# A change to a kernel

A Trainium2 kernel in raw Bass. Each change is traced through the code before it is run; then its result is given, and at the end why.

## The inputs

From the reference program:

~~~python
D_MODEL = 1024
BATCH = 1
SEQ = 512
DEPTH = 2
GRID_W = 64
D_GROUP = 256
N_GROUPS = 4
D_MIX = N_GROUPS * D_GROUP
HEAD_DIM = 64
CONV_A_WIDTH = 31
CONV_B_WIDTH = 3
SWA_Q_HEADS = D_GROUP // HEAD_DIM
SWA_KV_HEADS = 2
SWA_WINDOW = 128
SWA_BLOCK = 128
NA_HEADS = D_GROUP // HEAD_DIM
NA_KH_MAX = 8
NA_KW = 16
ROPE_THETA = 10000.0
EPS = 1e-6
NEG_INF = -1e30
SPLIT_SIZES = (
    D_GROUP, D_GROUP, D_GROUP,
    D_GROUP, D_GROUP, D_GROUP, D_GROUP,
    SWA_Q_HEADS * HEAD_DIM, SWA_KV_HEADS * HEAD_DIM,
    SWA_KV_HEADS * HEAD_DIM, D_GROUP,
    NA_HEADS * HEAD_DIM, NA_HEADS * HEAD_DIM,
    NA_HEADS * HEAD_DIM, D_GROUP,
)
D_IN = sum(SPLIT_SIZES)
POOL_GROUPS = 4
POOL_GROUP_DIM = D_MODEL // 16
POOL_WIDTH = POOL_GROUPS * POOL_GROUP_DIM
POOL_WINDOWS = (2, 4, 8, 16)
MLA_HEADS = 8
MLA_NOPE_DIM = D_MODEL // 16
MLA_ROPE_DIM = D_MODEL // 32
MLA_V_DIM = D_MODEL // 16
MLA_Q_RANK = 3 * D_MODEL // 8
MLA_KV_RANK = D_MODEL // 4
Q_BLOCK = 128
LRU_HEADS = 4
def setup_inputs(seed=0):
    out = dict(first_inputs(seed))
    for name, value in second_inputs(seed + 1).items():
        if name != "x":
            out[name + "_2"] = value
    return out
def setup_inputs(seed=0):
    import zlib
    import numpy as np
    out = dict(_drawn_inputs(seed))
    spreads = {}
    factors = {'conv_a_b': 4.096,
     'ln_a_g': 3.239,
     'ln_a_b': 8.0,
     'swa_sink': 8.0,
     'na_rpb': 8.0,
     'g_q_2': 8.0,
     'g_kv_2': 6.788,
     'b_lru_a_2': 48.336,
     'b_lru_x_2': 23.309,
     'b_gate_2': 8.0}
    for name, (base, spread) in spreads.items():
        noise = np.random.default_rng([zlib.crc32(name.encode()), seed]).standard_normal(out[name].shape)
        drawn = base * np.exp(spread * noise) if base else spread * noise
        out[name] = __import__('jax').numpy.asarray(drawn.astype(out[name].dtype))
    for name, factor in factors.items():
        out[name] = (out[name] * factor).astype(out[name].dtype)
    return out
~~~

## The kernel

This version passes the check below. Parts that the changes do not touch are left out, as marked.

~~~python
from contextlib import ExitStack
import numpy as np
import concourse.bass as bass
from concourse import mybir
F32 = mybir.dt.float32
F32R = mybir.dt.float32r
ALU = mybir.AluOpType
ACT = mybir.ActivationFunctionType
P = 128
S = 512
D = 1024
KT = D // P
DEPTH = 2
# ... lines 14 to 24 left out
EARLY = 3
# ... lines 26 to 39 left out
GAINS = {"b1": (0, KT), "b2": (2 * KT, 3 * KT), "between": 4 * KT, "last": 5 * KT}
# ... lines 41 to 43 left out
        self.sem, self.start, self.at_, off = sem, start, {}, 0
        for seg, reps, names in segments:
# ... lines 46 to 51 left out
    def at(self, l, name, seg="", i=0):
        k, step = self.at_[seg, name]
        return l * self.total + i * step + (self.start + k)
# ... lines 55 to 58 left out
        self.sem, self.n, self.recent = sem, 0, []
# ... lines 60 to 66 left out
    def event(self, count, l, name, seg="", i=0):
# ... lines 68 to 71 left out
B1_CHUNKS = [n for u in B1_UNITS for n in (("av" + u[1], "au" + u[1]) if u in ("a0", "a1") else (u + "0", u + "1"))]
# ... lines 73 to 114 left out
def _build(nc, dram, ctx):
# ... lines 116 to 123 left out
    Y = two("Y", [P, KT, S])
    W_hi = sb("W_hi", [P, SLOTS, 2048], F32R)
    before = ExitStack()
# ... lines 127 to 130 left out
    TMP = sb("TMP", [P, 2, S])
    ident = sb("ident", [P, P])
    ones = sb("ones", [P, P])
    PR = sb("PR", [P, 2, S])
# ... lines 135 to 141 left out
    PARF = sb("PARF", [P, 6 * KT])
    banks = [ctx.enter_context(nc.psum_tensor(f"bank{i}", [P, S], F32)) for i in range(8)]
    G, SC, TB, OB, NB = banks[0:2], banks[2:4], banks[4:6], banks[6], banks[7]
    w_raw = [sem(f"w_raw{n}") for n in range(SLOTS)]
    w_hi = sem("w_hi")
    w_lo = sem("w_lo")
# ... lines 148 to 162 left out
    b1 = Block()
    b1.done = Count(sem("proj_done1"), 1, [("", 1, B1_CHUNKS)])
    split_names = b1_splits()
    b1.hi = Count(sem("split_hi1"), 0, [("", 1, split_names)])
    b1.lo = Count(sem("split_lo1"), 0, [("", 1, b1_splits(True))])
    b1.pre = Count(sem("pre1"), 0, [("", 1, [n for n in split_names if n[0] in "my"
                                              or n in ("cq0", "cq1", "ck0")])])
    freed = [c for c in B1_CHUNKS if c[:2] not in ("dq", "dk", "dv", "bc") and c != "ck1"]
    b1.free = Count(sem("proj_free1"), 1, [("", 1, freed)])
    b1.aux = Count(sem("act_aux1"), 0, [("", 1, ["av0", "av1", "dz0", "dz1", "bc0", "bc1", "cz0", "cz1", "bz0", "bz1",
                                                 "ln0", "ln1", "az0", "az1"])])
    steps = [str(i) for i in range(2 * STEPS)]
    b1.sc = Count(sem("scores1"), 0, [("", 1, steps)])
    b1.red = Count(sem("rowmax1"), 0, [("", 1, steps)])
    b1.ex = Count(sem("exp1"), 0, [("", 1, steps)])
    b1.pn = Count(sem("probs1"), 0, [("", 1, steps)])
    b1.tr = Count(sem("transposed1"), 0, [("", 1, steps)])
    b1.pv = Count(sem("attended1"), 1, [("", 1, steps)])
    norms1 = ["n", "mean", "var"]
    b1.acc = Count(sem("norm_acc1"), 0, [("", 1, norms1)])
    b1.ss = Count(sem("norm_sum1"), 0, [("", 1, norms1)])
    b1.ms = Count(sem("norm_mean1"), 0, [("", 1, ["n"])])
    b1.rt = Count(sem("norm_root1"), 0, [("", 1, ["n", "var"])])
    b1.dg = Count(sem("norm_diag1"), 0, [("", 1, ["n", "var"])])
    b1.bc = Count(sem("norm_spread1"), 0, [("", 1, ["n", "var"])])
    b1.vt = Count(sem("values_rows1"), 0, [("", 1, ["0", "1", "c"])])
    b1.vd = Count(sem("values_done1"), 0, [("", 1, ["0", "1", "c"])])
    b1.layer = Count(sem("layer1"), 1, [("", 1, ["end"])])
    b2 = Block()
# ... lines 192 to 201 left out
    b2.done = Count(sem("proj_done2"), 1, [("", 1, lats + pools[:2]), ("h0", 1, pair_chunks),
                                            ("h1", 1, last_pair(pair_chunks)), ("mid", 1, late + gates),
                                            ("m", 3, gates), ("out", 1, outs), ("f0", 1, ups),
                                            ("f", 3, downs + ups), ("f3", 1, downs)])
# ... lines 206 to 213 left out
    b2.hi = Count(sem("split_hi2"), 0, sp)
    b2.lo = Count(sem("split_lo2"), 0, sp)
    qnames = [f"q{jj}{a}" for jj in range(2) for a in range(2)]
    b2.pre = Count(sem("pre2"), 0, [("", 1, ["l3", "l4", "kr"]),
                                     ("h0", 1, qnames[:2] + ["uc0"] + qnames[2:] + ["uc1"]), ("h1", 1, qnames),
                                     ("mid", 1, mid),
                                     ("m", 3, ["b0", "b1"]), ("m3", 1, ["b0", "b1"]),
                                     ("f0", 1, ups), ("f", 3, ups), ("f3", 1, [f"x{n}" for n in range(KT)])])
    heads_free = [f"{n}{jj}{s}" for jj in range(2) for n, s in
                  (("q", 0), ("q", 1), ("g", 0), ("g", 1), ("g", 2), ("g", 3))]
    b2.free = Count(sem("proj_free2"), 1, [("", 1, ["kv0", "kv1", "kr"] + pools[:2]), ("h0", 1, heads_free),
                                            ("h1", 1, last_pair(heads_free)),
                                            ("mid", 1, late + gates), ("m", 3, gates), ("out", 1, outs),
                                            ("f", 3, downs), ("f3", 1, downs)])
    b2.aux = Count(sem("act_aux2"), 2, [("h0", 1, [c for c in pair_chunks if c[0] == "g"]),
                                         ("h1", 1, [c for c in pair_chunks if c[0] == "g" and c not in late]),
                                         ("mid", 1, ["ra0", "rx0", "lt0", "la0", "sq0",
                                                     "ra1", "rx1", "lt1", "la1", "sq1"] + late + ["rt0", "rt1"] + gates),
                                         ("m", 3, gates), ("f0", 1, ups), ("f", 3, ups)])
    ps = [f"{jj}{s}" for jj in range(2) for s in range(4)]
    b2.sc = Count(sem("scores2"), 0, [("h0", 1, ps), ("h1", 1, ps)])
    b2.red = Count(sem("rowmax2"), 1, [("h0", 1, ps), ("h1", 1, ps)])
    b2.ex = Count(sem("exp2"), 0, [("h0", 1, ps), ("h1", 1, ps)])
    b2.pn = Count(sem("probs2"), 0, [("h0", 1, ps), ("h1", 1, ps)])
    b2.tr = Count(sem("transposed2"), 0, [("h0", 1, ps), ("h1", 1, ps)])
    b2.pv = Count(sem("attended2"), 1, [("h0", 1, ps), ("h1", 1, ps)])
    b2.sm = Count(sem("small2"), 0, [("", 1, ["a0", "x0", "a1", "x1", "p0", "p1"])])
    b2.br = Count(sem("branches2"), 1, [("m", 3, ["0", "1"]), ("m3", 1, ["0", "1"])])
    b2.brf = Count(sem("merged2"), 2, [("m", 3, ["0", "1"]), ("m3", 1, ["0", "1"])])
    pairs2 = ["0", "1"]
    b2.vt = Count(sem("values_rows2"), 0, [("h0", 1, pairs2), ("h1", 1, pairs2)])
    b2.vd = Count(sem("values_done2"), 0, [("h0", 1, pairs2), ("h1", 1, pairs2)])
    b2.lru = Count(sem("lru_ready2"), 0, [("", 1, ["c0", "c1"])])
    norms2 = ["n", "kv", "q", "e"]
    b2.acc = Count(sem("norm_acc2"), 0, [("", 1, norms2)])
    b2.ss = Count(sem("norm_sum2"), 0, [("", 1, norms2)])
    b2.ms = Count(sem("norm_mean2"), 0, [("", 1, ["n", "kv", "q"])])
    b2.rt = Count(sem("norm_root2"), 0, [("", 1, ["n", "kv", "q"])])
    b2.dg = Count(sem("norm_diag2"), 0, [("", 1, norms2)])
    b2.bc = Count(sem("norm_spread2"), 0, [("", 1, norms2)])
    b2.layer = Count(sem("layer2"), 1, [("", 1, ["end"])])
    bf = Block()
    bf.ss, bf.ms, bf.rt = (Count(sem(f"norm_{n}F"), 0, [("", 1, ["n"])]) for n in ("sum", "mean", "root"))
    bf.dg, bf.bc = (Count(sem(f"norm_{n}F"), 0, [("", 1, ["between", "n"])]) for n in ("diag", "spread"))
# ... lines 258 to 308 left out
    ACC2, ACCG = PR[:, 0, :], PR[:, 1, :]
# ... lines 310 to 318 left out
    def unit(b, l, k):
        return l * (U1 if b == 1 else U2) + (k if b == 1 else DEPTH * U1 + k)
# ... lines 321 to 328 left out
    def low_at(n, half=False):
        return 2 * n + (1 if half else 2)
    def raw_of(slot):
        return W_raw[:, slot, :]
    def consumed(n):
        if n < DEPTH * U1:
            l, k = divmod(n, U1)
            return b1.done.sem, b1.done.at(l, B1_CHUNKS[2 * k + 1])
# ... lines 337 to 380 left out
    def _(pool):
        nc.gpsimd.memset(ones[:], 1.0).then_inc(start, 1)
        n = 0
        for first, times in [(c.sem, c.start) for c in COUNTS if c.start]:
            for _ in range(times):
# ... lines 386 to 390 left out
                pool.sem_inc(first, 1)
        def low_part(n, s):
            pool.wait_ge(w_hi, n + 1)
            for k, part in enumerate(used(n)):
                ins = nc.gpsimd.tensor_tensor(W[1][:, s, part], W_raw[:, s, part],
                                              W[0][:, s, part].bitcast(F32), ALU.subtract)
                if k in (3, len(used(n)) - 1):
                    ins.then_inc(w_lo, 1)
        for n in range(EARLY):
# ... lines 400 to 407 left out
        for n in range(EARLY, UNITS):
# ... lines 409 to 411 left out
    def three(pe, out, pairs, skip=False, begun=False, more=False):
        n = len(pairs)
        for k, (lhs, rhs) in enumerate(pairs):
            for a, b in ((0, 0), (0, 1), (1, 0)):
                mm = pe.matmul(out, lhs[a], rhs[b], start=(not begun and k == 0 and a == 0 and b == 0),
                               stop=(not more and k == n - 1 and a == 1), skip_group_check=skip or begun or more)
        return mm
    def tiles(src):
        return lambda p, k: src[p][:, k, :]
    def chunk_pairs(s, c, src, kts=range(KT), at=0):
        return [([w_tile(p, s, at + k, c * P, P) for p in range(2)],
                 [src[p][:, kt, :] for p in range(2)]) for k, kt in enumerate(kts)]
    def by_tiles(pe, slot, src, ready, between={}, out=G):
        last = [None, None]
        for kt in range(KT):
            if kt in between:
                between[kt]()
            ready(kt)
            for c in range(2):
                for a, b in ((0, 0), (0, 1), (1, 0)):
                    last[c] = pe.matmul(out[c][:, :], w_tile(a, slot, kt, c * P, P), src[b][:, kt, :],
# ... lines 433 to 435 left out
    def pe_sums(pe, b, l, name, accs, ready=None):
        count, at = ready or (b.acc, l)
        pe.wait_ge(count.sem, count.at(at, name))
        for n, acc in enumerate(accs):
            for t in range(4):
                mm = pe.matmul(NB[:, 4 * n + t:4 * n + t + 1], acc[:, t * P:(t + 1) * P], ones[:, 0:1],
                               start=True, stop=True, skip_group_check=True)
        mm.then_inc(b.ss.sem, 1)
    def pe_spread(pe, b, l, name, diagonal=TMP[:, 0, :], bank=NB):
        pe.wait_ge(b.dg.sem, b.dg.at(l, name))
        for t in range(4):
            mm = pe.matmul(bank[:, t * P:(t + 1) * P], ones[:, :], diagonal[:, t * P:(t + 1) * P],
                           start=True, stop=True, skip_group_check=True)
        mm.then_inc(b.bc.sem, 1)
    def pe_transposes(pe, reach, probs=PR):
        for n in range(max(reach[0][1], reach[1][1])):
            for q in range(2):
                if reach[q][0] <= n < reach[q][1]:
                    mm = pe.transpose(TB[n // 2][:, (n % 2) * 256 + q * P:(n % 2) * 256 + (q + 1) * P],
                                      probs[:, q, n * P:(n + 1) * P], ident[:, :])
        return mm
    def pe_attend(pe, reach, values, probs):
        blocks = [(n, [q for q in range(2) if reach[q][0] <= n < reach[q][1]])
                  for n in range(max(reach[0][1], reach[1][1]))]
        blocks.sort(key=lambda block: -len(block[1]))
        for k, (n, qs) in enumerate(blocks):
            lo, hi = qs[0] * P, (qs[-1] + 1) * P
            for a, b in ((0, 0), (0, 1), (1, 0)):
                mm = pe.matmul(OB[:, lo:hi], values(a, n), probs[b][:, n, lo:hi], start=(k == 0 and a == 0 and b == 0),
# ... lines 465 to 471 stand in the diff
    def b1_keys(i):
        return ((0, 1, 2), (1, 2, 3))[i % 2]
    def b1_reach(i):
        return (((0, 2), (0, 3)), ((0, 3), (1, 3)))[i % 2]
    def b2_reach(s):
# ... lines 477 to 504 left out
    def _(pe):
        pe.wait_ge(start, 1)
        def begin_unit(b, l, k):
            n = unit(b, l, k)
            if n >= EARLY:
                pe.wait_ge(w_lo, low_at(n - EARLY))
        def by_halves(out, b, l, k, pairs):
            n = unit(b, l, k) - EARLY
            pe.wait_ge(w_lo, low_at(n, True))
            three(pe, out[:, :], pairs[:4], more=True)
            pe.wait_ge(w_lo, low_at(n))
            return three(pe, out[:, :], pairs[4:], begun=True)
        def early_tile(n, kt):
            if n < EARLY:
                pe.wait_ge(w_tiles, KT * n + kt + 1)
        for l in range(DEPTH):
            RAW, NORMED = operands(l)
            def free_bank(n):
                if n < 2:
# ... lines 524 to 530 stand in the diff
                    pe.wait_ge(b1.free.sem, b1.free.at(l, name))
                else:
                    reader = b1.aux if ("", name) in b1.aux.at_ else b1.lo
                    pe.wait_ge(reader.sem, reader.at(l, "cv" if name == "ck1" else name))
            def chunk(name):
                n = B1_CHUNKS.index(name)
# ... lines 537 to 541 left out
                if name in ("o00", "o01"):
                    pairs = chunk_pairs(slot_of(1, l, k), c, RAW)
                    three(pe, out[:, :], pairs[2:LAST_Y] + pairs[LAST_Y + 1:], more=True)
                    if c:
                        three(pe, out[:, :], pairs[:2], begun=True, more=True)
                    return
                elif name[0] == "o":
                    mm = three(pe, out[:, :], chunk_pairs(slot_of(1, l, k), c, RAW))
                else:
                    mm = three(pe, out[:, :], chunk_pairs(slot_of(1, l, k), c, RAW if name in ("av1", "au1") else NORMED))
                mm.then_inc(b1.done.sem, 1)
            def part(name, first, last):
                n = B1_CHUNKS.index(name)
                k, c = divmod(n, 2)
                if first == 0:
# ... lines 557 to 559 left out
                pairs = chunk_pairs(slot_of(1, l, k), c, NORMED)[first:last]
                mm = three(pe, b1_bank(name)[:, :], pairs, begun=first > 0, more=last < KT)
                if last == KT:
                    mm.then_inc(b1.done.sem, 1)
            def scores(i):
                if i in (0, STEPS):
                    pe.wait_ge(b1.lo.sem, b1.lo.at(l, "dk1" if i == 0 else "ck1"))
# ... lines 567 to 570 left out
                for q in range(2):
# ... lines 572 to 574 left out
                    mm = three(pe, SC[q][:, lo:hi], [([AQ[p][r, tq, qb:qb + P] for p in range(2)],
                                                         [AK[p][r, h // 2, at + lo:at + hi] for p in range(2)])])
                mm.then_inc(b1.sc.sem, 1)
            def values(c):
# ... lines 579 to 581 left out
                for t in range(4):
                    mm = pe.transpose(NB[:, t * P:(t + 1) * P], VT[:, c, HD + t * P:HD + (t + 1) * P], ident[:, :])
                mm.then_inc(b1.vd.sem, 1)
            def banded_values():
                pe.wait_ge(b1.vt.sem, b1.vt.at(l, "c"))
                pe.wait_ge(b1.lo.sem, b1.lo.at(l, f"pt{STEPS - 1}a"))
                for t in range(4):
                    mm = pe.transpose(TB[1][:, t * P:(t + 1) * P], PRE[:, 1, t * P:(t + 1) * P], ident[:, :])
                mm.then_inc(b1.vd.sem, 1)
            def transposes(i):
                pe.wait_ge(b1.pn.sem, b1.pn.at(l, str(i)))
                if i < STEPS:
# ... lines 594 to 596 left out
                    for n, (q, lo) in enumerate(near_slots(i)):
                        mm = pe.transpose(TB[i % 2][:, n * P:(n + 1) * P], PR[:, q, at + lo:at + lo + P], ident[:, :])
# ... lines 599 to 622 left out
            def first_tiles(k, kind):
                def ready(kt):
                    early_tile(unit(1, l, k), kt)
# ... lines 626 to 628 left out
            norms = (lambda: pe_sums(pe, b1, l, "n", (ACC1,)), lambda: pe_spread(pe, b1, l, "n"))
# ... lines 630 to 636 left out
            else:
                for mm in by_tiles(pe, slot_of(1, l, 1), RAW, first_tiles(1, ""), dict(zip((4, 6), norms)), out=TB):
                    mm.then_inc(b1.done.sem, 1)
            begin_unit(1, l, 2)
            for mm in by_tiles(pe, slot_of(1, l, 2), NORMED, first_tiles(2, "m"), out=SC):
# ... lines 642 to 645 left out
            chunk("dk1")
# ... lines 647 to 650 left out
            for i in range(2 * STEPS):
# ... lines 652 to 662 left out
                for piece in PARTS.get(i, ()):
# ... lines 664 to 666 left out
                if i == LN_STEP + 3:
                    pe_spread(pe, b1, l, "var")
                if i == LN_STEP + 1:
                    pe.wait_ge(b1.acc.sem, b1.acc.at(l, "mean"))
                    for c in range(2):
                        mm = pe.matmul(NB[:, :], ones[:, :], CA[:, c, :], start=(c == 0), stop=(c == 1))
                    mm.then_inc(b1.ss.sem, 1)
                attend(i)
                if i == LN_STEP + 2:
                    pe_sums(pe, b1, l, "var", (ACC1,))
                if i == 2 * STEPS - 2:
                    pe.wait_ge(b1.lo.sem, b1.lo.at(l, "yaz1"))
                    three(pe, G[0][:, :], chunk_pairs(slot_of(1, l, 14), 0, RAW, range(2)), begun=True, more=True)
            begin_unit(1, l, 15)
            third = chunk_pairs(slot_of(1, l, 15), 0, RAW)
            three(pe, SC[0][:, :], third[:LAST_Y] + third[LAST_Y + 1:], more=True)
            pe.wait_ge(b1.lo.sem, b1.lo.at(l, f"y{2 * STEPS - 1}"))
            for c in range(2):
                three(pe, G[c][:, :], chunk_pairs(slot_of(1, l, 14), c, RAW, (LAST_Y,), LAST_Y), begun=True).then_inc(b1.done.sem, 1)
            three(pe, SC[0][:, :], third[LAST_Y:LAST_Y + 1], begun=True).then_inc(b1.done.sem, 1)
            for name in B1_CHUNKS[31:]:
                chunk(name)
        for l in range(DEPTH):
# ... lines 690 to 704 stand in the diff
                    pe.wait_ge(b2.free.sem, b2.free.at(l, f"kv{n}"))
                elif name == "lr1":
                    pe.wait_ge(b2.free.sem, b2.free.at(l, "kr"))
                else:
                    pe.wait_ge(b2.lo.sem, b2.lo.at(l, f"l{n - 2}"))
                pairs = chunk_pairs(slot_of(2, l, k), c, H)
                if c == 0:
                    by_halves(G[0], 2, l, k, pairs).then_inc(b2.done.sem, 1)
                else:
                    three(pe, G[1][:, :], pairs).then_inc(b2.done.sem, 1)
                if name == "q00":
                    if not l:
                        pe_spread(pe, bf, 0, "between", TMP[:, 1, :], TB[0])
                    pe_sums(pe, b2, l, "kv", (ACC2,))
                if name == "q01":
                    pe_spread(pe, b2, l, "kv")
                if name == "lr0":
                    pe_sums(pe, b2, l, "q", (ACC2,))
            pe_spread(pe, b2, l, "q")
            for j in range(2):
                pe.wait_ge(b2.lo.sem, b2.lo.at(l, "l2"))
                for jj in range(2):
                    uk = 4 + 3 * jj
                    ju = unit(2, l, uk) + 6 * j
                    slot = slot_of(2, l, uk)
                    pe.wait_ge(w_lo, low_at(ju - EARLY))
                    def bank(count, name, back=0):
                        pe.wait_ge(count.sem, count.at(l, name, f"h{j}") - back)
                    def q_chunk(a):
                        lhs = [([w_tile(p, slot, kt, a * P, P) for p in range(2)],
                                [lat(p, kt) for p in range(2)]) for kt in range(3)]
                        return three(pe, G[a][:, :], lhs)
                    bank(b2.free, f"q{jj}0", 2)
                    q_chunk(0).then_inc(b2.done.sem, 1)
                    bank(b2.red, f"{jj}0", 1)
                    three(pe, SC[0][:, :], [([w_tile(p, slot, 3 + kt, 0, P) for p in range(2)],
                                             [lat(p, 3 + kt) for p in range(2)]) for kt in range(2)]
                          ).then_inc(b2.done.sem, 1)
                    bank(b2.free, f"q{jj}0", 1)
                    q_chunk(1).then_inc(b2.done.sem, 1)
                    pe.wait_ge(b2.lo.sem, b2.lo.at(l, "kr"))
                    three(pe, NB[:, :], [([w_tile(p, slot, 3 + kt, P, P) for p in range(2)],
                                          [lat(p, 3 + kt) for p in range(2)]) for kt in range(2)]
                          ).then_inc(b2.done.sem, 1)
                    def scores(s):
                        a, half = divmod(s, 2)
                        bank(b2.lo, f"q{jj}{a}")
                        if s == 0:
                            bank(b2.lo, f"k{jj}1")
                        bank(b2.red, f"{jj}{s}", 1)
                        for q in range(2):
                            qb = (2 * half + q) * P
                            w = P * b2_reach(s)[q][1]
                            mm = three(pe, SC[q][:, 0:w], [([Q2[p][0:96, qb:qb + P] for p in range(2)],
                                                           [K2[p][0:96, a, 0:w] for p in range(2)])])
                        mm.then_inc(b2.sc.sem, 1)
                    scores(0)
                    bank(b2.vt, f"{jj}")
# ... lines 763 to 772 stand in the diff
                        ahead = 4 if s == 1 else 0
                        if ahead:
                            bank(b2.free, f"q{jj}1")
                            second = chunk_pairs(slot_of(2, l, gk), 1, H)
                            three(pe, G[1][:, :], second[:ahead], more=True)
                        if s < 3:
                            scores(s + 1)
                        bank(b2.pn, f"{jj}{s}")
                        if s:
                            bank(b2.lo, f"pt{jj}{s - 1}" + ("b" if (s - 1) % 2 else "a"))
                        pe_transposes(pe, b2_reach(s)).then_inc(b2.tr.sem, 1)
                        if s == 2:
                            pe.wait_ge(w_lo, low_at(unit(2, l, gk) + 6 * j - EARLY))
                        if s > 1:
                            bank(b2.free, f"g{jj}{s - 2}")
                        if s == 0:
                            three(pe, G[0][:, :], first[5:], begun=True).then_inc(b2.done.sem, 1)
                        elif ahead:
                            three(pe, G[1][:, :], second[ahead:], begun=True).then_inc(b2.done.sem, 1)
                        else:
                            three(pe, G[s % 2][:, :], chunk_pairs(slot_of(2, l, gk), s % 2, H)).then_inc(b2.done.sem, 1)
                        bank(b2.lo, f"pt{jj}{s}" + ("b" if half else "a"))
                        if s:
                            bank(b2.lo, f"y{jj}{s - 1}")
                        pe_attend(pe, b2_reach(s), lambda p, n: V2[p][:, n, :], PT2).then_inc(b2.pv.sem, 1)
            def small(name, src, operand, out):
                pe.wait_ge(b2.lo.sem, b2.lo.at(l, *src))
                col = {"p": 0, "a": 2, "x": 4}[name[0]] + int(name[1])
                three(pe, out[:, :], [([w_tile(p, slot_of(2, l, 16), col, 0, P) for p in range(2)],
                                       [Y[p][:, operand, :] for p in range(2)])]).then_inc(b2.sm.sem, 1)
            def gate_chunks(k, bank_read, between=None):
                pairs = [chunk_pairs(slot_of(2, l, k), c, H) for c in range(2)]
                bank_read(0)
                by_halves(G[0], 2, l, k, pairs[0]).then_inc(b2.done.sem, 1)
                bank_read(1)
                if between:
                    three(pe, G[1][:, :], pairs[1][:4], more=True)
                    between()
                    three(pe, G[1][:, :], pairs[1][4:], begun=True).then_inc(b2.done.sem, 1)
                else:
                    three(pe, G[1][:, :], pairs[1]).then_inc(b2.done.sem, 1)
            begin_unit(2, l, 16)
            pe.wait_ge(b2.lo.sem, b2.lo.at(l, "pt13b", "h1"))
            for c in range(2):
                small(f"a{c}", (f"uc{c}", "h1"), 6 + c, TB[c])
                if c:
                    pe.wait_ge(b2.lo.sem, b2.lo.at(l, "y13", "h1"))
                small(f"x{c}", (f"uc{c}", "h1"), 6 + c, (NB, OB)[c])
            gate_chunks(17, lambda c: pe.wait_ge(b2.free.sem, b2.free.at(l, f"pl{c}", "h1")),
                        lambda: [small(f"p{c}", (f"pm{c}", "mid"), c, SC[c]) for c in range(2)])
# ... lines 823 to 839 stand in the diff
                            lambda c: pe.wait_ge(b2.free.sem, b2.free.at(l, f"t{c}", "m", m) - 2))
            branches("m3", 0, 25)
            begin_unit(2, l, 26)
            pe.wait_ge(b2.lo.sem, b2.lo.at(l, "b1", "m", 2))
            for c in range(2):
                pe.wait_ge(b2.free.sem, b2.free.at(l, f"t{c}", "m", 2))
                three(pe, G[c][:, :], chunk_pairs(slot_of(2, l, 26), c, MRG)[:6], more=True)
            pe.wait_ge(b2.lo.sem, b2.lo.at(l, "b1", "m3"))
            for c in range(2):
                three(pe, G[c][:, :], chunk_pairs(slot_of(2, l, 26), c, MRG)[6:], begun=True).then_inc(b2.done.sem, 1)
            for n in range(2, KT):
# ... lines 851 to 854 left out
                three(pe, G[c][:, :], chunk_pairs(slot_of(2, l, k), c, MRG)).then_inc(b2.done.sem, 1)
            def up(first, seg, i, bank_read):
                for n in range(KT):
                    if n % 2 == 0:
                        begin_unit(2, l, first + n // 2)
# ... lines 860 to 863 left out
                    pairs = chunk_pairs(slot_of(2, l, first + n // 2), n % 2, H)
                    if seg == "f0" and n == 0:
                        three(pe, G[0][:, :], pairs[:KT - 1], more=True)
                        pe.wait_ge(b2.lo.sem, b2.lo.at(l, f"e{KT - 1}", "n2"))
                        three(pe, G[0][:, :], pairs[KT - 1:], begun=True).then_inc(b2.done.sem, 1)
                    else:
                        three(pe, G[n % 2][:, :], pairs).then_inc(b2.done.sem, 1)
                    if seg == "f0" and n == 0:
                        pe_sums(pe, b2, l, "e", (ACC2,))
            def down(first, seg, i, last_up):
                for n in range(KT):
                    if n % 2 == 0:
                        begin_unit(2, l, first + n // 2)
# ... lines 877 to 880 left out
                    pairs = chunk_pairs(slot_of(2, l, first + n // 2), n % 2, Y)
                    if n == 0:
                        pe.wait_ge(b2.lo.sem, last_up(b2.lo, KT - 2))
                        three(pe, G[0][:, :], pairs[:KT - 1], more=True)
                        pe.wait_ge(b2.lo.sem, last_up(b2.lo, KT - 1))
                        three(pe, G[0][:, :], pairs[KT - 1:], begun=True).then_inc(b2.done.sem, 1)
                    else:
                        three(pe, G[n % 2][:, :], pairs).then_inc(b2.done.sem, 1)
            pe.wait_ge(b2.lo.sem, b2.lo.at(l, f"e{KT - 2}", "n2"))
            up(30, "f0", 0, lambda n: pe.wait_ge(b2.free.sem, b2.free.at(l, f"o{6 + n}", "out")))
            pe_spread(pe, b2, l, "e", PR[:, 1, :])
# ... lines 892 to 896 left out
        pe_sums(pe, bf, 0, "n", (ACC2,), (b2.acc, DEPTH))
        pe_spread(pe, bf, 0, "n", bank=OB)
    @block.scalar
    def _(act):
# ... lines 901 to 908 left out
        def prep(b, l, k):
            n = unit(b, l, k)
            act.wait_ge(w_raw[n % SLOTS], 16 * (n // SLOTS + 1))
            act.wait_ge(*own.last(1))
            parts = used(n)
            if parts[0].stop == P:
                ends = [t[:, n % SLOTS, :].rearrange("p (k n) -> p k n", n=256)[:, 0:len(parts), 0:P] for t in (W[0], W_raw)]
            else:
                ends = [t[:, n % SLOTS, 0:parts[-1].stop] for t in (W[0], W_raw)]
            nc.scalar.activation(ends[0], ends[1], ACT.Copy).then_inc(w_hi, own.reach(w_hi, n + 1))
        def hi(b, l, name, out, in_, seg="", i=0, **more):
            act.wait_ge(*own.last(1))
            nc.scalar.activation(out, in_, ACT.Copy, **more).then_inc(b.hi.sem, own.event(b.hi, l, name, seg, i))
# ... lines 922 to 980 left out
        for l in range(DEPTH):
# ... lines 982 to 988 left out
            def chunk(name, begun=False, last=True):
# ... lines 990 to 1008 left out
                elif kind in ("dz", "cz", "bz", "az"):
                    if name in ("dz1", "cz0", "cz1", "bz0"):
                        act.wait_ge(b1.free.sem, b1.free.at(l, {"dz1": "dz0", "cz0": "dz1", "cz1": "cz0",
# ... lines 1012 to 1127 left out
        for l in range(DEPTH):
# ... lines 1129 to 1132 left out
            def q_latent(k):
                act.wait_ge(b2.done.sem, b2.done.at(l, ("q00", "q01", "q2")[k]))
                col = P2["g_lat"] + k
                hi(b2, l, f"l{k}", lat(0, k), G[k % 2][:, :], scale=PAR2[:, col:col + 1])
# ... lines 1137 to 1158 left out
            for j in range(2):
                for jj in range(2):
                    uk = 4 + 3 * jj
# ... lines 1162 to 1178 left out
                    for s in range(4):
                        act.wait_ge(b2.tr.sem, b2.tr.at(l, f"{jj}{s}", f"h{j}"))
                        act.wait_ge(b2.pv.sem, b2.pv.at(l, f"{jj}{s}", f"h{j}") - 1)
                        for n in range(1 + s % 2):
                            hi(b2, l, f"pt{jj}{s}" + "ab"[n], PT2[0][:, 2 * n:2 * n + 2, :],
                               TB[n][:, :].rearrange("p (a n) -> p a n", a=2), f"h{j}")
                        if s == 0:
                            q_part(1)
                            softmax(1)
                            prep(2, l, uk + 2 + 6 * j)
                        elif s < 3:
                            softmax(s + 1)
                        if s == 2:
                            prep(2, l, uk + 3 + 6 * j)
                        if (j, jj, s) == (1, 1, 1):
                            for c in range(2):
                                act.wait_ge(b2.pre.sem, b2.pre.at(l, f"uc{c}", "h0"))
                                hi(b2, l, f"uc{c}", Y[0][:, 6 + c, :], TMP[:, c, :], "h1")
                        if (j, jj, s) == (1, 1, 3):
                            prep(2, l, 17)
# ... lines 1199 to 1203 left out
                        hi(b2, l, f"y{jj}{s}",
                           Y[0][r, bass.ds(2 * j + (2 + jj), 1), half * 256:(half + 1) * 256].rearrange(
                               "p a n -> p (a n)"), OB[r, 0:256], f"h{j}")
# ... lines 1207 to 1209 left out
            hi(b2, l, "pm0", Y[0][:, 0, :], PRE[:, 0, :], "mid")
            prep(2, l, 18)
            for c in range(2):
                act.wait_ge(b2.sm.sem, b2.sm.at(l, f"a{c}"))
                act.wait_ge(*own.last(1))
                nc.scalar.activation(L[:, c, 1, :], TB[c][:, :], ACT.Tanh, bias=HB[:, c:c + 1], scale=0.5) \
# ... lines 1216 to 1218 left out
                nc.scalar.activation(L[:, c, 2, :], (NB, OB)[c][:, :], ACT.Tanh, bias=HB[:, 2 + c:3 + c], scale=0.5) \
# ... lines 1220 to 1233 left out
                if c == 0:
                    act.wait_ge(b2.pre.sem, b2.pre.at(l, "pm1", "mid"))
                    hi(b2, l, "pm1", Y[0][:, 1, :], PRE[:, 1, :], "mid")
            for n in range(2):
                gate_tanh(late[n], "mid", 14 + n)
            for c in range(2):
                act.wait_ge(b2.lru.sem, b2.lru.at(l, f"c{c}"))
                act.wait_ge(*own.last(1))
                nc.scalar.activation(L[:, c, 1, :], L[:, c, 3, :], ACT.Sqrt) \
                    .then_inc(b2.aux.sem, own.event(b2.aux, l, f"rt{c}", "mid"))
            def third_tanh(turn, seg, i, first):
                for c in range(2):
                    act.wait_ge(b2.free.sem, b2.free.at(l, f"t{c}", seg, i))
                    act.wait_ge(*own.last(1))
# ... lines 1248 to 1258 stand in the diff
                    act.wait_ge(b2.pre.sem, b2.pre.at(l, f"b{c}", seg, i))
                    hi(b2, l, f"b{c}", MRG[0][:, bass.ds(tile + c, 1), :].rearrange("p a n -> p (a n)"),
                       PRE[:, c, :], seg, i, scale=0.5)
            for m in range(3):
                prep(2, l, 20 + 2 * m)
                prep(2, l, 21 + 2 * m)
                merged("m", m, 2 * m)
                third_tanh(2 * m, "m", m, 22)
            prep(2, l, 26)
            prep(2, l, 27)
            merged("m3", 0, 6)
            for k in range(KT):
# ... lines 1271 to 1273 left out
                if k % 2 and k < KT - 1:
                    prep(2, l, 28 + k // 2)
            act.wait_ge(*own.last(1))
            nc.scalar.activation(spare_a[:, :], ones[:, 0:1], ACT.Copy).then_inc(act_step, own.step())
            def up(k, seg, i):
                for n in range(KT):
                    if n % 2 == 0:
                        prep(2, l, k + n // 2)
                    act.wait_ge(b2.done.sem, b2.done.at(l, f"u{n}", seg, i))
                    act.wait_ge(*own.last(1))
                    nc.scalar.activation(TMP[:, n % 2, :], G[n % 2][:, :], ACT.Relu) \
                        .then_inc(b2.aux.sem, own.event(b2.aux, l, f"u{n}", seg, i))
                    act.wait_ge(b2.pre.sem, b2.pre.at(l, f"u{n}", seg, i))
                    hi(b2, l, f"u{n}", Y[0][:, n, :], PRE[:, n % 2, :], seg, i)
                prep(2, l, k + 4)
            def down(k):
                for n in range(3):
                    prep(2, l, k + n)
            up(31, "f0", 0)
            if l + 1 < DEPTH:
# ... lines 1294 to 1300 left out
            for k in range(KT):
                if k in (2, 4, 6) and l + 1 < DEPTH:
                    prep(2, l, 60 + k // 2 - 1)
                elif k in (2, 4):
                    prep(2, l, 60 + k // 2 - 1)
                if l + 1 < DEPTH:
# ... lines 1307 to 1309 left out
        root(bf, 0, "n")
    @block.vector
    def _(dve):
        own = Own(dve_step)
        def lo(b, l, name, out, in_, hi_, seg="", i=0, half=False, behind=1):
# ... lines 1315 to 1321 left out
        def mark(count, l, name, seg="", i=0):
            dve.wait_ge(*own.last(0))
            nc.vector.memset(spare_v[:, :], 0.0).then_inc(count.sem, own.event(count, l, name, seg, i))
        def diagonals(b, l, name, spread=True):
# ... lines 1326 to 1329 left out
            if spread:
                dve.wait_ge(b.bc.sem, b.bc.at(l, name))
# ... lines 1332 to 1393 left out
        def spread_scale(b, l, name):
            dve.wait_ge(b.ss.sem, b.ss.at(l, name))
            dve.wait_ge(*own.last(1))
            nc.vector.tensor_scalar(NR[:, 0:4], NB[:, 0:4], 1.0 / D, EPS, ALU.mult, ALU.add).then_inc(dve_step, own.step())
# ... lines 1398 to 1411 left out
        def squares(acc, src, first, ready=None):
            dve.wait_ge(*own.last(0))
            nc.vector.tensor_tensor(acc if first else PRE[:, 1, :], src, src, ALU.mult).then_inc(dve_step, own.step())
# ... lines 1415 to 1421 left out
        def row_max(b, l, name, reach, masks, scale, exp_scale, seg="", i=0, sink=None, at=(PR, 0)):
# ... lines 1423 to 1438 left out
        def normalise(b, l, name, reach, sink, seg="", i=0, at=(PR, 0)):
# ... lines 1440 to 1457 left out
        between, mix = (PARF[:, g:g + KT] for g in (GAINS["between"], GAINS["b2"][0]))
        dve.wait_ge(*own.last(1))
        nc.vector.tensor_tensor(GX[:, 0:KT], between, mix, ALU.mult).then_inc(dve_step, own.step())
        dve.wait_ge(*own.last(1))
        nc.vector.tensor_tensor(GX[:, KT:2 * KT], between, between, ALU.mult).then_inc(dve_step, own.step())
# ... lines 1463 to 1475 left out
        for l in range(DEPTH):
# ... lines 1477 to 1485 left out
            nc.vector.tensor_copy(RB1[:, :], NB[:, :]).then_inc(dve_step, own.step())
# ... lines 1487 to 1535 left out
            def chunk(name):
# ... lines 1537 to 1550 left out
                elif kind == "bx":
                    dve.wait_ge(b1.aux.sem, b1.aux.at(l, f"bc{c}"))
# ... lines 1553 to 1651 left out
            def norm_step(i, turn):
# ... lines 1653 to 1672 left out
                elif i == LN_STEP + 4:
                    c = ("exp", "probs").index(turn)
                    dve.wait_ge(b1.bc.sem, b1.bc.at(l, "var"))
# ... lines 1676 to 1742 left out
            for k in range(KT):
# ... lines 1744 to 1752 left out
                else:
# ... lines 1754 to 1756 left out
                    if k == 0:
                        nc.vector.tensor_scalar(ACCG, square, gain2, None, ALU.mult).then_inc(dve_step, own.step())
                    elif k < KT - 1:
                        nc.vector.scalar_tensor_tensor(ACCG, square, gain2, ACCG, ALU.mult, ALU.add) \
                            .then_inc(dve_step, own.step())
                    else:
                        nc.vector.scalar_tensor_tensor(ACCG, square, gain2, ACCG, ALU.mult, ALU.add) \
# ... lines 1764 to 1767 left out
        def final_norm():
            for k in range(KT):
                col = GAINS["last"] + k
                dve.wait_ge(*own.last(1))
                nc.vector.scalar_tensor_tensor(X[:, k, :], X[:, k, :], PARF[:, col:col + 1], OB[:, :],
                                               ALU.mult, ALU.mult).then_inc(final.sem, own.event(final, 0, str(k)))
        def norm_between(ks):
            for k in ks:
                col = GAINS["between"] + k
                dve.wait_ge(*own.last(1))
                nc.vector.scalar_tensor_tensor(X[:, k, :], X[:, k, :], PARF[:, col:col + 1], TB[0][:, :],
                                               ALU.mult, ALU.mult).then_inc(dve_step, own.step())
        for l in range(DEPTH):
            if l:
                mean(b2, l, "n")
            else:
                dve.wait_ge(b2.ss.sem, b2.ss.at(l, "n"))
                dve.wait_ge(*own.last(1))
                nc.vector.tensor_scalar(MEAN[:, 4:8], NB[:, 0:4], 1.0 / D, EPS, ALU.mult, ALU.add) \
# ... lines 1787 to 1790 left out
                nc.vector.scalar_tensor_tensor(MEAN[:, 0:4], NB[:, 4:8], 1.0 / D, EPA[:, :], ALU.mult, ALU.add) \
# ... lines 1792 to 1795 left out
            if not l:
                dve.wait_ge(*own.last(1))
                nc.vector.reciprocal(NR[:, 4:8], NR[:, 4:8]).then_inc(dve_step, own.step())
                diagonal(bf, 0, "between", TMP[:, 1, :], 4)
# ... lines 1800 to 1802 left out
            dve.wait_ge(b2.bc.sem, b2.bc.at(l, "n"))
            dve.wait_ge(*own.last(1))
            nc.vector.tensor_copy(RB2[:, :], OB[:, :]).then_inc(dve_step, own.step())
            for n in range(2):
                dve.wait_ge(b2.done.sem, b2.done.at(l, f"kv{n}"))
                dve.wait_ge(*own.last(1))
                nc.vector.tensor_copy(GT[:, n, :], G[n][:, :]).then_inc(b2.free.sem, own.event(b2.free, l, f"kv{n}"))
            for n in range(2):
                squares(ACC2, GT[:, n, :], n == 0)
            mark(b2.acc, l, "kv")
            def q_latent(k):
                dve.wait_ge(b2.hi.sem, b2.hi.at(l, f"l{k}"))
                dve.wait_ge(*own.last(1))
                nc.vector.tensor_copy(GT[:, 2 + k, :], G[k % 2][:, :]).then_inc(dve_step, own.step())
                dve.wait_ge(*own.last(0))
                nc.vector.scalar_tensor_tensor(lat(1, k), GT[:, 2 + k, :], par("g_lat", k), lat(0, k).bitcast(F32),
                                               ALU.mult, ALU.subtract) \
                    .then_inc(b2.lo.sem, own.event(b2.lo, l, f"l{k}"))
                squares(ACC2, GT[:, 2 + k, :], k == 0)
                if k == 2:
                    mark(b2.acc, l, "q")
# ... lines 1824 to 1832 stand in the diff
                nc.vector.scalar_tensor_tensor(PRE[:, k % 2, :], GT[:, k - 3, :], par("g_lat", k),
                                               NB[:, :], ALU.mult, ALU.mult) \
                    .then_inc(b2.pre.sem, own.event(b2.pre, l, f"l{k}"))
# ... lines 1836 to 1843 stand in the diff
                .then_inc(dve_step, own.step())
            dve.wait_ge(*own.last(1))
            nc.vector.tensor_tensor(TMP[64:96, 1, :], G[1][96:128, :], CS2[96:128, :], ALU.mult) \
                .then_inc(b2.free.sem, own.event(b2.free, l, "kr"))
            dve.wait_ge(*own.last(0))
            nc.vector.tensor_tensor(PRE[64:96, 1, :], TMP[64:96, 0, :], TMP[64:96, 1, :], ALU.add) \
# ... lines 1850 to 1853 left out
            def receive(name, out, seg):
                dve.wait_ge(b2.done.sem, b2.done.at(l, name, seg))
                dve.wait_ge(*own.last(1))
                nc.vector.tensor_tensor(out, G[int(name[-1]) % 2][:, :], RB2[:, :], ALU.mult) \
# ... lines 1858 to 1862 left out
            dve.wait_ge(b2.bc.sem, b2.bc.at(l, "q"))
            dve.wait_ge(*own.last(1))
            nc.vector.tensor_tensor(QS, CS2[:, :], NB[:, :], ALU.mult).then_inc(dve_step, own.step())
# ... lines 1866 to 1938 left out
                        def at(part):
                            return Y[part][r, bass.ds(2 * j + (2 + jj), 1), half * 256:(half + 1) * 256].rearrange(
                                "p a n -> p (a n)")
# ... lines 1942 to 1995 left out
            for c in range(2):
                dve.wait_ge(b2.aux.sem, b2.aux.at(l, f"sq{c}", "mid"))
                dve.wait_ge(*own.last(1))
                nc.vector.scalar_tensor_tensor(L[:, c, 3, :], L[:, c, 1, :], 1.0, L[:, c, 3, :], ALU.add, ALU.mult) \
                    .then_inc(b2.lru.sem, own.event(b2.lru, l, f"c{c}"))
# ... lines 2001 to 2052 left out
                    def at(part):
                        return MRG[part][:, bass.ds(tile + c, 1), :].rearrange("p a n -> p (a n)")
# ... lines 2055 to 2060 left out
            for k in range(KT):
# ... lines 2062 to 2073 left out
                if k:
                    dve.wait_ge(*own.last(1))
                    nc.vector.tensor_tensor(ACC2, ACC2, PRE[:, 1, :], ALU.add).then_inc(dve_step, own.step())
# ... lines 2077 to 2106 left out
            dve.wait_ge(b2.bc.sem, b2.bc.at(l, "e"))
            dve.wait_ge(*own.last(1))
            nc.vector.tensor_copy(RB, NB[:, :]).then_inc(dve_step, own.step())
# ... lines 2110 to 2250 left out
~~~

## The check

Each version is built for the chip and then run in the instruction-level simulator with its race detector on. The run must end, and the outputs must be finite and agree with the reference within bounds. A version can fail by a data race, a semaphore race, a deadlock, NaN or inf, wrong values, a read of memory that it has not written, or a refusal by the build. The simulator fills memory that was never written with NaN and refuses most reads of bytes that still belong to an earlier tile. The race detector takes semaphore waits and drains, with what follows from them, as order. Queue order serves between TensorE's matmuls and transposes, except in the row-tile case below; on another engine it does not order a compute instruction's write after an earlier compute instruction's read, whatever the distance. It also counts as data races, when nothing orders them, two engines on one PSUM bank and 32-partition quadrant, reads included; two matmuls from different row tiles of one tiling mode into one bank and quadrant; and two Pool instructions in which different Q7 cores both read or both write the same 16 partitions, the cores being counted from each operand's start partition. A wait on an engine's compute instruction covers its earlier compute instructions. Most reads of SBUF or PSUM bytes last written under another tensor's name are refused, padding included.

## Change 1, to the kernel above

~~~diff
--- before.py
+++ after.py
@@ -465,7 +465,7 @@
                                stop=(k == len(blocks) - 1 and a == 1), skip_group_check=True)
         return mm
     def b1_bank(name):
-        if name in ("o10", "o11"):
+        if name in ("o10", "o11", "o30", "o31"):
             return SC[int(name[2])]
         kind = TB if name in ("av1", "au1", "dv0", "dv1") else SC if name[:2] == "dq" else G
         return kind[B1_CHUNKS.index(name) % 2]
@@ -524,7 +524,7 @@
                     pe.wait_ge(b1.free.sem, b1.free.at(l, "av0") - 1)
                     return
                 name = {"dk0": "av0", "dk1": "au0", "dv0": "av1", "dv1": "au1", "dz0": "dk0",
-                        "dz1": "dk1", "o20": "o00", "o21": "o01"}.get(B1_CHUNKS[n], B1_CHUNKS[n - 2])
+                        "dz1": "dk1", "o20": "o00", "o21": "o01", "o30": "o10", "o31": "o11"}.get(B1_CHUNKS[n], B1_CHUNKS[n - 2])
                 if B1_CHUNKS[n] in ("av1", "au1", "dq0", "dq1", "o11"):
                     return
                 if ("", name) in b1.free.at_:
@@ -690,15 +690,18 @@
             if l:
                 pe.wait_ge(b2.free.sem, b2.free.at(l, "kv0") - 1)
             else:
-                pe.wait_ge(b1.free.sem, b1.free.at(DEPTH - 1, "o31"))
+                pe.wait_ge(b1.free.sem, b1.free.at(DEPTH - 1, "o21"))
             def latent_tile(kt):
                 if kt % 4 == 0:
                     pe.wait_ge(w_lo, low_at(unit(2, l, 0) - EARLY, kt < 4))
                 pe.wait_ge(b2.lo.sem, b2.lo.at(l, f"n{kt}"))
             for mm in by_tiles(pe, slot_of(2, l, 0), H, latent_tile,
-                               {2: lambda: pe_sums(pe, b2, l, "n", (ACC2,) if l else (ACC2, ACCG)),
-                                6: lambda: pe_spread(pe, b2, l, "n", bank=OB)}):
+                               {2: lambda: pe_sums(pe, b2, l, "n", (ACC2,)),
+                                6: lambda: pe_spread(pe, b2, l, "n", bank=OB)} if l else
+                               {4: lambda: pe_sums(pe, b2, l, "n", (ACC2, ACCG))}):
                 mm.then_inc(b2.done.sem, 1)
+            if not l:
+                pe_spread(pe, b2, l, "n", bank=OB)
             for n, name in enumerate(lats[2:] + pools[:2]):
                 k, c = 1 + n // 2, n % 2
                 if n < 2:
@@ -763,10 +766,12 @@
                     for t in range(4):
                         mm = pe.transpose(NB[:, t * P:(t + 1) * P], value_rows(j, jj)[:, t * P:(t + 1) * P], ident[:, :])
                     mm.then_inc(b2.vd.sem, 1)
-                    pe.wait_ge(w_lo, low_at(unit(2, l, uk + 1) + 6 * j - EARLY))
+                    pe.wait_ge(w_lo, low_at(unit(2, l, uk + 1) + 6 * j - EARLY, True))
                     bank(b2.free, f"q{jj}0")
                     first = chunk_pairs(slot_of(2, l, uk + 1), 0, H)
-                    three(pe, G[0][:, :], first[:5], more=True)
+                    three(pe, G[0][:, :], first[:4], more=True)
+                    pe.wait_ge(w_lo, low_at(unit(2, l, uk + 1) + 6 * j - EARLY))
+                    three(pe, G[0][:, :], first[4:5], begun=True, more=True)
                     for s in range(4):
                         a, half = divmod(s, 2)
                         gk = uk + 1 + s // 2
@@ -823,17 +828,29 @@
             gate_chunks(18, lambda c: pe.wait_ge(b2.free.sem, b2.free.at(l, f"g1{2 + c}", "mid")))
             def branches(seg, i, k):
                 slot, n = slot_of(2, l, k), unit(2, l, k) - EARLY
-                for c in range(2):
+                def banks_of(c):
+                    return ((SC[0], TB[0], SC[1]), (TB[1], OB, NB))[c]
+                def attention_part(c):
                     pe.wait_ge(b2.brf.sem, b2.brf.at(l, str(c), seg, i) - 2)
                     pe.wait_ge(b2.aux.sem, b2.aux.at(l, "rx1", "mid"))
-                    pool_, mla, lru = ((SC[0], TB[0], SC[1]), (TB[1], OB, NB))[c]
                     pe.wait_ge(w_lo, low_at(n, True))
-                    three(pe, mla[:, :], chunk_pairs(slot, c, Y, (2, 3, 4, 5), 0))
+                    three(pe, banks_of(c)[1][:, :], chunk_pairs(slot, c, Y, (2, 3, 4, 5), 0))
+                def other_parts(c):
+                    pool_, mla, lru = banks_of(c)
                     pe.wait_ge(w_lo, low_at(n))
                     pe.wait_ge(b2.pre.sem, b2.pre.at(l, "py1", "mid"))
                     pe.wait_ge(b2.lo.sem, b2.lo.at(l, "py1", "mid"))
                     three(pe, lru[:, :], chunk_pairs(slot, c, Y, (6, 7), 4))
                     three(pe, pool_[:, :], chunk_pairs(slot, c, Y, (0, 1), 6)).then_inc(b2.br.sem, 1)
+                if (seg, i) == ("m", 0):
+                    attention_part(0)
+                    attention_part(1)
+                    other_parts(0)
+                    other_parts(1)
+                else:
+                    for c in range(2):
+                        attention_part(c)
+                        other_parts(c)
             for m in range(3):
                 branches("m", m, 19 + 2 * m)
                 gate_chunks(20 + 2 * m,
@@ -1248,11 +1265,10 @@
                     nc.scalar.activation(PR[:, c, :], PR[:, c, :], ACT.Tanh, scale=0.5,
                                          bias=HB[:, bass.ds(turn + (first + c), 1)]) \
                         .then_inc(b2.aux.sem, own.event(b2.aux, l, f"t{c}", seg, i))
+            prep(2, l, 19)
             for name, tile in (("lh0", 6), ("lh1", 7), ("py0", 0), ("py1", 1)):
                 act.wait_ge(b2.pre.sem, b2.pre.at(l, name, "mid"))
                 hi(b2, l, name, Y[0][:, tile, :], PRE[:, tile % 2, :], "mid")
-                if name == "lh1":
-                    prep(2, l, 19)
             third_tanh(0, "mid", 0, 20)
             def merged(seg, i, tile):
                 for c in range(2):
@@ -1824,9 +1840,6 @@
             mean(b2, l, "kv", 2 * P, EPA[:, :])
             q_latent(0)
             diagonals(b2, l, "kv", spread=False)
-            if not l:
-                dve.wait_ge(bf.bc.sem, bf.bc.at(0, "between"))
-                norm_between(range(4))
             dve.wait_ge(b2.bc.sem, b2.bc.at(l, "kv"))
             for k in (3, 4):
                 dve.wait_ge(*own.last(1))
@@ -1836,8 +1849,11 @@
                 lo(b2, l, f"l{k}", lat(1, k), PRE[:, k % 2, :], lat(0, k))
             q_latent(1)
             if not l:
+                dve.wait_ge(bf.bc.sem, bf.bc.at(0, "between"))
+                norm_between(range(4))
+            q_latent(2)
+            if not l:
                 norm_between(range(4, KT))
-            q_latent(2)
             dve.wait_ge(b2.done.sem, b2.done.at(l, "kr"))
             dve.wait_ge(*own.last(1))
             nc.vector.tensor_tensor(TMP[64:96, 0, :], G[1][64:96, :], CS2[64:96, :], ALU.mult) \
~~~

### Trace

**Step 1. Hunks in order.**
1. `b1_bank`: o30 and o31 move from G[0]/G[1] to SC[0]/SC[1].
2. `free_bank`: o30 waits for o10, and o31 for o11.
3. PE, start of block 2: at l=0 the entry wait drops from o31 to o21. At l=0 the sums into NB move from kt 2 to kt 4, and the spread into OB moves behind all eight tiles. At l=1 kt 2 and kt 6 stay.
4. PE, heads: G[0] starts after the half count of `w_lo`, four tiles first, then the full count and tile 4.
5. PE, `branches`: at ("m", 0) the order becomes attention 0, attention 1, others 0, others 1 (TB[0], TB[1], then SC, OB, NB).
6. ACT: `prep(2, l, 19)` moves ahead of the hi copies of lh0 to py1.
7. DVE: at l=0 the bf.bc wait and `norm_between(range(4))` move behind `q_latent(1)`, and the second half behind `q_latent(2)`.

**Step 2. SC for o30/o31.** `third` on unit 15 is o10 and goes to SC[0]. `B1_CHUNKS[31:]` then gives o11 (SC[1]), o20 (G[0]), o21 (G[1]), o30 (SC[0]), o31 (SC[1]). Is SC[0] still being read as o10 when o30 starts? The map turns o30 into "o10", which is in `freed`, so the wait is `b1.free.at(l, "o10")`. The same holds for o31 and o11. The readers' lines are left out; o10/o11 already sit in SC, so a reader choosing through `b1_bank` follows the change, but that cannot be seen.

**Step 3. Next users of these banks.** At the next b1 layer, `b1.free.at(l, "av0") - 1` equals every free event of the layer before, o31 included. dq0/dq1 enter SC later on the same PE queue and return without a wait, so they lean on that earlier wait. In block 2 at l=0, G[0]/G[1] were last o20/o21, and the o21 wait covers both. SC[0] is first written in the heads after `bank(b2.red, f"{jj}0", 1)`, a wait for a previous event only. Does anything order it after DVE's read of o31? Those come from DVE behind its residual work, and a wait on an engine's compute instruction covers its earlier compute instructions. This is ordered.

**Step 4. Sums and spread at l=0.** PE tiles kt 0..3 wait for lo n0..n3. At kt 4 `pe_sums` waits for acc "n", then NB gets columns 0..7 from ACC2 and ACCG. Acc "n" needs DVE's loop over eight k, which needs o31 done; PE issued o31 before. The old order asked for acc at kt 2 already, so no new cycle comes from acc. Tiles 4..7 wait for n4..n7, kv0/kv1 are signalled, and then the spread waits for dg "n". DVE wants ss "n" first (given at kt 4), then waits for bc "n" before it copies OB and G. Could DVE sit at bc "n" with lo n6 or n7 unissued? The lo lines of the normalisation loop are left out. The loop over k stands printed before `final_norm` and before the block that waits for ss, and its last trip makes the acc sum; nothing printed puts a lo behind bc. PE reaches `b2.free` kv0 only after the spread, so DVE's `tensor_copy(GT...)` behind bc "n" is reachable.

**Step 5. OB, NB and TMP at that point.** The NB write follows acc "n", and the OB write follows dg "n". Both are DVE events later than the o31 free that the old wait asked for. The diagonal in TMP[:, 0, :] is read by PE, and DVE waits for bc "n" before it writes TMP[:, 0, :] again. The old o31 wait leaves no gap here.

**Step 6. Half weights in the heads.** `low_part` increments at k == 3 and at the last part. `low_at(n, True)` is 2n+1 and `low_at(n)` is 2n+2. `first[:4]` uses weight tiles 0..3, just what the half count covers, and tile 4 follows the full count. Flags: start on pair 0 only; tile 4 has begun and more; `first[5:]` ends the group. The full wait still precedes the s loop, so PE asks for nothing sooner than before.

**Step 7. Branches, first trip.** attention_part(1) now writes TB[1] before the py1 waits. Who read TB[1] last? `small("a1", ..., TB[1])`, read by ACT's Tanh for a1. The rx1 event stands behind it on ACT, and the wait for rx1 comes before the matmul. Operand Y tiles 2..5: PE waited for lo y13 in h1 before small x1. Weight tiles are 0..3 under the half count. The brf wait for c=1 at l=0 is 2+2-2 = 2, met by the two starting increments; at l=1 it is 8+2 = 10, all of layer 0. Neither needs br "0" of this trip. SC, NB and OB stay behind py1. Each bank holds one complete group, so the warning on two open groups in a bank does not bite. The Trainium skill's PSUM page says collisions count by bank and quadrant; DVE reading TB[0]/SC after br "0" while PE writes TB[1], OB and NB shares none.

**Step 8. prep(19) earlier.** It waits for the raw DMA of unit 19, which hangs on an older unit's consumption. Could PE's consumption need the lh or py hi copies now behind it? ACT has already passed `gate_tanh(late[1])`, which needs the second chunk of unit 17. PE issued small p0/p1 (unit 16) ahead of that chunk's end. Unit 18 needs only free g12/g13 from DVE. SLOTS is left out; for three or more slots, unit 16 or older is the condition and it is already met. `w_hi` order stays 18, 19, 20, and `b2.hi` order is unchanged. hi lh0 reads DVE's PRE, so the changed neighbour carries no dependency on ACT's own write.

**Step 9. DVE shuffle.** TMP[:, 1, :] (between diagonal) is read by PE after q00. Next DVE write: kr's `TMP[64:96, 1, :]`, behind the bf.bc wait. What lies between, diagonals kv in TMP[:, 0, :], l3/l4 and `q_latent(1)` among it, does not touch TMP[:, 1, :]. TB[0]: its next writer is `pe_transposes`, after `b2.pn` from DVE, later than norm_between(4..7). Cycle check: q2 needs lo l0; kr needs lo l1, now before the bf.bc wait; the following chunk needs lo l2, before the second half. PE issues the between spread right after q00, with bf.dg given earlier. New adjacencies (diagonals to l3, `q_latent(1)` to `q_latent(2)`'s neighbours) are either those of l=1 or have X instructions between them, which share no written bytes with them.

**Step 10. Weighing.** No printed line leaves a read or write unordered and no cycle closes. The riskiest new access is the TB[1] write in attention_part(1), closed by `b2.aux.at(l, "rx1", "mid")`; next is the relaxed block-2 entry, closed by the o21 wait for G and lo n7 for SC. Remaining doubt lies in left-out reader lines for o30/o31 and the place of lo n7. The forecast is a pass.

Verdict before the run: it passes the check (chance of passing: 86 in 100).

### Result

The version passed the check. It also gave the right result on a Trainium2 chip.

## Why change 1 passed

A near version deadlocked:

~~~text
DeadlockException: Deadlock detected!
simulate(): machine quiescent with 17 timeline(s) still parked — deadlock:
  core 0 I-12900: parked on SemWait { wait: SyncWait { sync_type: semaphore, id: 148, ant_name: Some("proj_done2"), wait_mode: sem_ge_imm, wait_value: Some(4), wait_reg: None }, receive_overhead_ns: 4 }
  core 0 I-132: parked on SemWait { wait: SyncWait { sync_type: semaphore, id: 148, ant_name: Some("proj_done2"), wait_mode: sem_ge_imm, wait_value: Some(5), wait_reg: None }, receive_overhead_ns: 0 }
[cut]
~~~

From that version to this one:

~~~diff
--- before.py
+++ after.py
@@ -699,6 +699,8 @@
                                {2: lambda: pe_sums(pe, b2, l, "n", (ACC2,)),
                                 6: lambda: pe_spread(pe, b2, l, "n", bank=OB)} if l else
-                               {5: lambda: pe_sums(pe, b2, l, "n", (ACC2, ACCG))}):
+                               {4: lambda: pe_sums(pe, b2, l, "n", (ACC2, ACCG))}):
                 mm.then_inc(b2.done.sem, 1)
+            if not l:
+                pe_spread(pe, b2, l, "n", bank=OB)
             for n, name in enumerate(lats[2:] + pools[:2]):
                 k, c = 1 + n // 2, n % 2
@@ -716,5 +718,4 @@
                 if name == "q00":
                     if not l:
-                        pe_spread(pe, b2, l, "n", bank=OB)
                         pe_spread(pe, bf, 0, "between", TMP[:, 1, :], TB[0])
                     pe_sums(pe, b2, l, "kv", (ACC2,))
~~~

The easiest place to break is the move of `pe_spread(pe, b2, l, "n", bank=OB)` at l=0. DVE waits for `b2.bc.at(l, "n")` before it copies OB into RB2, and only afterwards copies G[0] and G[1] into GT, raising `b2.free` for kv0 and kv1. PE waits for `b2.free.at(l, f"kv{n}")` before it starts q00 and q01. The spread must therefore be issued ahead of the q00 wait. The passing version puts it under `if not l:` directly after the eight tiles, before that loop.

The near version placed the same call under `if name == "q00":`, behind q00's matmuls. PE then needs free kv0, DVE needs bc "n", and only PE's later spread gives bc "n". `proj_done2` starts at 1, kv0 and kv1 bring it to 3, so q00 is 4 and q01 is 5. The message shows waits for exactly 4 and 5 parked, so waits for q00 and q01 to be done; it does not say which queues hold them. PE's own wait is not among the lines printed.

The near version also had `pe_sums` at kt 5 instead of 4. The kt change alone is not run; the printed waits give it no part in the cycle. The deciding rule, that an increment must not stand behind a wait depending on it, follows from the code, and the message agrees.

The trace in hindsight. The forecast was right. Step 4 decided it: it followed bc "n" into DVE's GT copies and noted that PE reaches the kv0 wait only after the spread, exactly the order the near version broke. Steps 1, 7 and 10 name the wrong bank for `attention_part(1)`: it writes `banks_of(1)[1]`, which is OB, while TB[1] is the pool bank and stays behind the py1 waits in `other_parts(1)`. Step 7's claim that OB stays behind py1 is therefore false for this trip. The outcome is unchanged, because OB last held `small("x1", ...)`, whose ACT read raises rx1, the very event that `attention_part` waits for. Step 10 ranked this misnamed write as riskiest and did not name the spread's position. Step 2 (the readers of o30/o31), step 3 (DVE's residual work before n7), step 4 (the place of the lo n6 and n7 lines) and step 8 (SLOTS) rested on left-out lines. The simulator pass settles for this build that none of these gives a race or deadlock the checker sees; the chip run adds a right result.

To carry over. When a broadcast or sum on the TensorE queue is moved past other matmuls, list the waits it now stands behind and check that none is raised by an engine which first needs that broadcast; here it had to stay ahead of the `b2.free` kv0 wait.
